# A change to a kernel

A Trainium2 kernel in raw Bass. Each change is traced through the code before it is run; then its result is given, and at the end why.

## The inputs

From the reference program:

~~~python
D_MODEL = 1024
BATCH = 1
SEQ = 256
DEPTH = 2
N_ATTN = (DEPTH + 1) // 2
N_LRU = DEPTH // 2
N_DENSE = (DEPTH + 1) // 2
N_MOE = DEPTH // 2
N_HEADS = 8
HEAD_DIM = D_MODEL // N_HEADS // 2
V_DIM = 2 * HEAD_DIM
Q_BLOCK = 128
SCALE = HEAD_DIM ** -0.5
NEG_INF = -1e30
NUM_BUCKETS = 32
MAX_EXACT = NUM_BUCKETS // 2
MAX_DISTANCE = 128
D_RNN = 1280
N_LRU_BLOCKS = 10
LRU_BLOCK = D_RNN // N_LRU_BLOCKS
CONV_WIDTH = 4
LRU_C = 8.0
D_FF = 2816
N_EXPERTS = 8
TOP_K = 2
D_FF_EXPERT = 3584
NORM_EPS = 1e-6
SUBLN_EPS = 1e-5
kernel_name = "hybrid_diffattn_rglru_moe"
~~~

The reference program's inputs, by name, type and shape:

~~~text
x: float32 [1, 256, 1024]
norm_mix: float32 [2, 1024]
norm_ffn: float32 [2, 1024]
norm_final: float32 [1024]
rel_bias: float32 [32, 8]
attn_w_qkv: float32 [1, 1024, 3072]
attn_w_o: float32 [1, 1024, 1024]
attn_lambda_q1: float32 [1, 64]
attn_lambda_k1: float32 [1, 64]
attn_lambda_q2: float32 [1, 64]
attn_lambda_k2: float32 [1, 64]
attn_subln: float32 [1, 128]
lru_w_in: float32 [1, 1024, 2560]
lru_conv_w: float32 [1, 4, 1280]
lru_conv_b: float32 [1, 1280]
lru_gate_a_w: float32 [1, 10, 128, 128]
lru_gate_a_b: float32 [1, 1280]
lru_gate_x_w: float32 [1, 10, 128, 128]
lru_gate_x_b: float32 [1, 1280]
lru_lambda: float32 [1, 1280]
lru_w_out: float32 [1, 1280, 1024]
ffn_w_gate: float32 [1, 1024, 2816]
ffn_w_up: float32 [1, 1024, 2816]
ffn_w_down: float32 [1, 2816, 1024]
moe_router: float32 [1, 1024, 8]
moe_w_gate: float32 [1, 8, 1024, 3584]
moe_w_up: float32 [1, 8, 1024, 3584]
moe_w_down: float32 [1, 8, 3584, 1024]
~~~

## The kernel

This version passes the check below. Parts that the changes do not touch are left out, as marked.

~~~python
import math
from contextlib import ExitStack
import numpy as np
import concourse.bass as bass
from concourse import mybir
F32 = mybir.dt.float32
F32R = mybir.dt.float32r
BF16 = mybir.dt.bfloat16
I32 = mybir.dt.int32
ALU = mybir.AluOpType
ACT = mybir.ActivationFunctionType
AX_X = mybir.AxisListType.X
P = 128
# ... lines 14 to 19 left out
def build_trunk(nc, x, norm_mix, norm_ffn, norm_final, rel_bias, w_qkv, w_o, lq1, lk1, lq2, lk2, subln,
                w_in, conv_w, conv_b, ga_w, ga_b, gx_w, gx_b, lam_p, w_out,
                f_gate, f_up, f_down, router, m_gate, m_up, m_down, out):
    _, S, D = x.shape
    NB = S // P
# ... lines 25 to 31 left out
    R = w_out.shape[1]
    RB = R // P
    FF = f_gate.shape[2]
    E = m_gate.shape[1]
# ... lines 36 to 41 left out
    XP = 3
# ... lines 43 to 128 left out
    with ExitStack() as ctx:
        def sb(name, shape, dt=F32):
            return ctx.enter_context(nc.sbuf_tensor(name, shape, dt))
        def sem(name):
            return ctx.enter_context(nc.semaphore(name))
        w_ring = sb("w_ring", [P, WR, PIECE])
        w_hi = sb("w_hi", [P, HR, PIECE], F32R)
        w_lo = sb("w_lo", [P, HR, PIECE], F32R)
        xres = sb("xres", [P, NB, D])
        hn = sb("hn", [P, NB, D])
        gain = sb("gain", [P, D])
        xt_hi = sb("xt_hi", [P, KC, S], F32R)
        xt_lo = sb("xt_lo", [P, KC, S], F32R)
        split = sb("split", [P, 6656], F32R)
        work = sb("work", [P, 10760])
        ident = sb("ident", [P, P])
        iota_s = sb("iota_s", [P, P])
        tri = sb("tri", [P, P], BF16)
        ones = sb("ones", [P, P], BF16)
        rw = sb("rw", [P, KC, E])
        small = sb("small", [P, 466])
# ... lines 150 to 173 left out
        combs = small[:, 276:276 + NB * (E + XP + 1)].rearrange("p (b n) -> p b n", b=NB)
# ... lines 175 to 185 left out
        member = small[:, 376:376 + 2 * NB].rearrange("p (b n) -> p b n", b=NB)
        slot_next = small[:, 380:382]
# ... lines 188 to 206 left out
        act_f = work[:, 0:1024].rearrange("p (b n) -> p b n", b=NB)
        aT_hi = split[:, 0:1024].rearrange("p (s t) -> p s t", s=4)
        aT_lo = split[:, 1024:2048].rearrange("p (s t) -> p s t", s=4)
        rt = work[:, 0:2560].rearrange("p (n t) -> p n t", n=RB)
        ix = work[:, 2560:5120].rearrange("p (n t) -> p n t", n=RB)
        ra = work[:, 5120:7680].rearrange("p (n t) -> p n t", n=RB)
        gate = work[:, 0:2560].rearrange("p (n t) -> p n t", n=RB)
        wga = work[:, 7680:8960].rearrange("p (n e) -> p n e", n=RB)
        wgx = work[:, 8960:10240].rearrange("p (n e) -> p n e", n=RB)
        hs = work[:, 7680:10240].rearrange("p (n t) -> p n t", n=RB)
        xb = work[:, 10240:10240 + 2 * 259].rearrange("p (n t) -> p n t", n=2)
        xc = hn[:, 0, :].rearrange("p (j n t) -> p j n t", j=2, n=2)
        ig = hn[:, 1, 512:1024].rearrange("p (n t) -> p n t", n=2)
        root_row = hn[:, 1, 0:S]
        yT_hi = split[:, 0:2560].rearrange("p (n t) -> p n t", n=RB)
        yT_lo = split[:, 2560:5120].rearrange("p (n t) -> p n t", n=RB)
        act_e = work[:, 0:WIDE]
        xtf = work[:, 0:2048] .rearrange("p (c t) -> p c t", c=KC)
        rt_b = [work[:, 2048 + 16 * k:2064 + 16 * k].rearrange("p (b e) -> p b e", b=NB) for k in range(12)]
        H_PARTS = ((0, slice(0, 1024)), (1, slice(0, 512)), (1, slice(512, 1024)))
        y_hi = split[:, 4096:5120]
        y_lo = split[:, 5120:6144]
        onehot = split[:, 6144:6400].rearrange("p (b s) -> p b s", b=NB)
        onehotT = split[:, 6400:6656]
        eT_hi = [split[:, 2048 * k:2048 * k + 1024].rearrange("p (s t) -> p s t", s=8) for k in range(2)]
        eT_lo = [split[:, 2048 * k + 1024:2048 * k + 2048].rearrange("p (s t) -> p s t", s=8) for k in range(2)]
        fetched = work[:, 8704:9728]
        row_squares = work[:, 8704:9728]
        pair = work[:, 2240:2368].rearrange("p (b e f) -> p b e f", b=NB, e=E)
        above = work[:, 2368:2496].rearrange("p (b e f) -> p b e f", b=NB, e=E)
        bound = work[:, 2496:2560].rearrange("p (e f) -> p e f", e=E)
        slot_root = small[:, 388:389]
        squares = work[:, 0:2048].rearrange("p (b n) -> p b n", b=NB)
        y_rows = work[:, 9728:10752]
        x_ring = work[:, 2560:2560 + XR * PIECE].rearrange("p (k n) -> p k n", k=XR)
        def land(n):
            s = land_slot(n)
            return x_ring[:, s, :] if s < XR else w_ring[:, s - XR, :]
# ... lines 245 to 250 stand in the diff
        GATE_BANKS = (6, 7, 1, 0, 5)
        LG, POS = 2, 3
        X_BANKS = (2, 3, 4, 5)
        O_BANKS = (3, 6, 3, 4)
        L_BANKS = (1, 2, 3, 4)
        ROOTS = 5
        G_MIX1, G_FFN0, G_FFN1 = KC, 2 * KC, 3 * KC
        landed = [sem(f"landed{s}") for s in range(XR + WR)]
        hi_ready, lo_ready, piece_used = sem("hi_ready"), sem("lo_ready"), sem("piece_used")
        in_x, in_table = [sem(f"in_x{b}") for b in range(NB)], sem("in_table")
        in_small, in_gain, in_lru, in_rel, rel_out = (sem("in_small"), sem("in_gain"),
                                                            sem("in_lru"), sem("in_rel"), sem("rel_out"))
        consts, late_consts = sem("consts"), sem("late_consts")
        dve_link, act_link, pool_link = sem("dve_link"), sem("act_link"), sem("pool_link")
        x_ready, sq_ready, var_ready, root_ready, hn_ready = (sem("x_ready"), sem("sq_ready"), sem("var_ready"),
                                                              sem("root_ready"), sem("hn_ready"))
        xt_ps, xt_hi_ok, xt_lo_ok = sem("xt_ps"), sem("xt_hi_ok"), sem("xt_lo_ok")
        prm_ps, prm_ok, rel_row_ok = sem("prm_ps"), sem("prm_ok"), sem("rel_row_ok")
        in_rows, sub_ok, osq_ok = sem("in_rows"), sem("sub_ok"), sem("osq_ok")
        lam_dot, lam_exp, decay_exp, decay_in = sem("lam_dot"), sem("lam_exp"), sem("decay_exp"), sem("decay_in")
        q_out, k_out, v_out_a, v_out_d = sem("q_out"), sem("k_out"), sem("v_out_a"), sem("v_out_d")
        s_done, masked, exp_done, probs = sem("s_done"), sem("masked"), sem("exp_done"), sem("probs")
        t_done, aT_ok, o_done = sem("t_done"), sem("aT_ok"), sem("o_done")
        ovar, oroot, on_ready = sem("ovar"), sem("oroot"), sem("on_ready")
        fs, fa, ft, fh, fl = sem("f_silu"), sem("f_act"), sem("f_tr"), sem("f_hi"), sem("f_lo")
        xb_zero, gexp_in, gexp_ok = sem("xb_zero"), sem("gexp_in"), sem("gexp_ok")
        cur_ok = sem("cur_ok")
        xb_ok, xc_ok, ri_ps, ri_ok, ix_ok = sem("xb_ok"), sem("xc_ok"), sem("ri_ps"), sem("ri_ok"), sem("ix_ok")
        a_ok = sem("a_ok")
        t_ok, sqt_ok, gelu_ok, y_ok, yh_ok, yl_ok = (sem("t_ok"), sem("sqt_ok"), sem("gelu_ok"), sem("y_ok"),
                                                     sem("yh_ok"), sem("yl_ok"))
        xtf_a, xtf_d, log_ps, sel_ok, pos_ps, route_ok = (sem("xtf_a"), sem("xtf_d"), sem("log_ps"), sem("sel_ok"),
                                                          sem("pos_ps"), sem("route_ok"))
        dl_ok, de_ok = sem("dl_ok"), sem("de_ok")
        oh_ok, oht_ps, oht_ok = sem("oh_ok"), sem("oht_ps"), sem("oht_ok")
        gat_ps, gat_hi, gat_lo = sem("gat_ps"), sem("gat_hi"), sem("gat_lo")
        es_ok, ea_ok, et_ps, eh_ok, el_ok = sem("es_ok"), sem("ea_ok"), sem("et_ps"), sem("eh_ok"), sem("el_ok")
        ys_hi, ys_lo, sc_ps, sc_ok, out_done = sem("ys_hi"), sem("ys_lo"), sem("sc_ps"), sem("sc_ok"), sem("out_done")
        member_ok, slot_ps, slot_ok, ys_ok = sem("member_ok"), sem("slot_ps"), sem("slot_ok"), sem("ys_ok")
        slot_link, col_ok, y_done = sem("slot_link"), sem("col_ok"), sem("y_done")
        last_ok = sem("last_ok")
        rows_in_h, rows_in_x, x_back = sem("rows_in_h"), sem("rows_in_x"), sem("x_back")
        pool_go = sem("pool_go")
        xg_ok, out_ok = sem("xg_ok"), sem("out_ok")
        hn_b1 = sem("hn_b1")
        w1_hi, w1_lo = sem("w1_hi"), sem("w1_lo")
        sroot_ps, sroot_ok = sem("sroot_ps"), sem("sroot_ok")
        root_ps, gate_raw, ixs_ok = sem("root_ps"), sem("gate_raw"), sem("ixs_ok")
        in_w0, w0_hi, w0_lo, rel_scaled = sem("in_w0"), sem("w0_hi"), sem("w0_lo"), sem("rel_scaled")
        in_g, g_ps, gcol_ok, rw_ok = sem("in_g"), sem("g_ps"), sem("gcol_ok"), sem("rw_ok")
        sum_ps, rstd_ok, hcol_lo = sem("sum_ps"), sem("rstd_ok"), sem("hcol_lo")
        INIT = 32
        block = ctx.enter_context(nc.Block())
        @block.sync
        def _(sp):
            for b in range(NB):
                sp.dma_start(xres[:, b, :], x[0, b * P:(b + 1) * P, :]).then_inc(in_x[b], 16)
            def load(n, src, uses=0):
                if n >= WR:
                    sp.wait_ge(lo_ready, uses * PASS + (n - land_back(n) + 1))
                dst = land(n)[:, 0:src.shape[1] * src.shape[2]]
                sp.dma_start(dst.rearrange("p (c n) -> p c n", c=src.shape[1]), src).then_inc(landed[land_slot(n)], 16)
            for part in range(2):
                sp.dma_start(land(0)[:, 1024 * part:1024 * part + 1024].rearrange("p (c n) -> p c n", c=4),
                             static[0][:, 4 * part:4 * part + 4, :]).then_inc(landed[land_slot(0)] if part else in_w0, 16)
            for n in range(1, WR):
                load(n, static[n])
            for n in range(WR, P_MOE):
                if n == P_IN - 3:
                    sp.wait_ge(on_ready, 4)
                    sp.dma_start(gain[:, :], norm_ffn[1:2, :].to_broadcast([P, D])).then_inc(in_gain, 16)
                    sp.dma_start(wga, ga_w[0].rearrange("n d e -> d n e")).then_inc(in_lru, 16)
                    sp.dma_start(wgx, gx_w[0].rearrange("n d e -> d n e")).then_inc(in_lru, 16)
                load(n, static[n])
            sp.wait_ge(y_ok, 4)
            with nc.sync.Fori(0, E) as p:
                for j, src in enumerate(expert_pieces(p)):
                    load(P_MOE + j, src, uses=p)
            sp.wait_ge(hn_ready, 3)
            sp.dma_start(gain[:, :], norm_final.rearrange("(a n) -> a n", a=1).to_broadcast([P, D])).then_inc(in_gain, 16)
            sp.wait_ge(route_ok, 1)
            total = nc.sync.value_load(passes.bitcast(I32), min_val=E, max_val=E + XP)
            with nc.sync.If(total > E):
                with nc.sync.Fori(E, total) as p:
                    e = nc.sync.value_load(small[0:1, bass.ds(p + (312 - E), 1)].bitcast(I32), min_val=0,
# ... lines 336 to 346 left out
        def _(pool):
# ... lines 348 to 376 left out
            skew = bass.AP(rel_scratch.tensor, 0, [[1, P], [3 * P, HEADS], [1, S]])
            pool.dma_start(bias, skew).then_inc(in_rel, 16)
            nc.gpsimd.affine_select(out=tri[:, :], in_=tri[:, :], compare_op=ALU.is_ge, fill=1.0,
                                    base=0, pattern=[[-1, P]], channel_multiplier=1).then_inc(late_consts, 1)
            nc.gpsimd.memset(ones[:, :], 1.0).then_inc(late_consts, 1)
            nc.gpsimd.iota(iota_s[:, :], pattern=[[1, P]], base=0, channel_multiplier=0,
                           allow_small_or_imprecise_dtypes=True).then_inc(late_consts, 1)
            nc.gpsimd.iota(iota_e, pattern=[[1, E]], base=0, channel_multiplier=0,
                           allow_small_or_imprecise_dtypes=True).then_inc(late_consts, 1)
            for b in range(NB):
                nc.gpsimd.iota(member[:, b, 0:1], pattern=[[1, 1]], base=1 + P * b, channel_multiplier=1,
                               allow_small_or_imprecise_dtypes=True).then_inc(late_consts, 1)
            nc.gpsimd.iota(spare_row, pattern=[[1, 1]], base=1 + S, channel_multiplier=1,
                           allow_small_or_imprecise_dtypes=True).then_inc(late_consts, 1)
# ... lines 391 to 406 left out
            def fetch(p):
                pool.wait_ge(slot_ok, p + 2)
                nc.gpsimd.sem_inc(pool_go, 1)
                nc.gpsimd.indirect_dma_start(out=fetched, out_offset=None, in_=h_rows[:, :],
                                             in_offset=bass.IndirectOffsetOnAxis(ap=fetch_rows, axis=0),
                                             ).then_inc(rows_in_h, 16)
            def add_back(p):
# ... lines 414 to 417 left out
                nc.gpsimd.indirect_dma_start(out=x_rows[:, :],
                                             out_offset=bass.IndirectOffsetOnAxis(ap=add_rows, axis=0),
                                             in_=y_rows, in_offset=None, compute_op=ALU.add).then_inc(rows_in_x, 16)
# ... lines 421 to 435 left out
        def _(act):
# ... lines 437 to 465 left out
            def xt_gain(g, chunks, banks, count):
                for c in chunks:
                    act.wait_ge(xt_ps, count + c + 1)
# ... lines 469 to 474 left out
            def xt_sub(count, banks, c0):
                for j, b in enumerate(banks):
                    act.wait_ge(xt_ps, count + j + 1)
# ... lines 478 to 781 left out
        def _(dve):
# ... lines 783 to 785 left out
            def link(ins):
                links[0] += 1
                ins.then_inc(dve_link, 1)
                dve.wait_ge(dve_link, links[0])
            def lo_upto(n):
                while done[0] <= n:
                    k = done[0]
                    dve.wait_ge(hi_ready, k + 1)
                    V.tensor_tensor(w_lo[:, half_slot(k), :], land(k), w_hi[:, half_slot(k), :].bitcast(F32),
                                    ALU.subtract).then_inc(lo_ready, 1)
                    done[0] += 1
            def rsqrt(out, var, root_of, tmp, last=None):
# ... lines 798 to 800 left out
                if last is None:
                    link(V.scalar_tensor_tensor(out, tmp, 1.5, out, ALU.add, ALU.mult))
                else:
                    V.scalar_tensor_tensor(out, tmp, 1.5, out, ALU.add, ALU.mult).then_inc(rstd_ok, 1)
                    dve.wait_ge(rstd_ok, last)
            def variance(t):
                dve.wait_ge(sq_ready, 2 * t + 2)
                V.tensor_scalar(nt, ss, 1.0 / D, 1e-6, ALU.mult, ALU.add).then_inc(var_ready, 1)
# ... lines 809 to 819 left out
            def xt_gain(g, chunks, banks, count):
                for c in chunks:
                    dve.wait_ge(xt_hi_ok, count + c + 1)
                    o = 256 * (c // len(banks))
                    V.scalar_tensor_tensor(xt_lo[:, c, :], ps[:, banks[c % len(banks)], o:o + 256],
                                           gcol[:, g + c:g + c + 1], xt_hi[:, c, :].bitcast(F32),
                                           ALU.mult, ALU.subtract).then_inc(xt_lo_ok, 1)
            def xt_sub(count, banks, c0):
                for j, b in enumerate(banks):
                    dve.wait_ge(xt_hi_ok, count + j + 1)
                    chunks = slice(c0 + 2 * j, c0 + 2 * j + 2)
                    V.scalar_tensor_tensor(xt_lo[:, chunks, :].rearrange("p c t -> p (c t)"), ps[:, b, :], sub_col,
                                           xt_hi[:, chunks, :].rearrange("p c t -> p (c t)").bitcast(F32),
                                           ALU.mult, ALU.subtract).then_inc(xt_lo_ok, 1)
            def mask(h):
# ... lines 835 to 839 left out
                for c in range(2):
                    for b in range(2):
                        n0, n1 = 256 * (1 - b), 256 + 128 * (1 - b)
                        k = 2 * c + b
                        V.tensor_tensor_reduce(out=ex[:, h % 2, c, n0:n1], in0=ps[:, 4 + c, n0:n1],
                                               in1=bias[:, h, P * (b + 1) - 1::-1], scale=-SCALE, scalar=3e38, op0=ALU.add,
                                               op1=ALU.min, accum_out=mx[:, h % 2, k:k + 1]).then_inc(masked, 1)
            def mix(h):
# ... lines 848 to 851 left out
                V.scalar_tensor_tensor(e[:, 0, 0:256], e[:, 1, 0:256], m[:, 1:2], e[:, 0, 0:256], ALU.mult, ALU.add)
                V.scalar_tensor_tensor(e[:, 0, 256:384], e[:, 1, 256:384], m[:, 0:1], e[:, 0, 256:384],
                                       ALU.mult, ALU.add).then_inc(probs, 1)
# ... lines 855 to 860 left out
            def head_norm(k):
# ... lines 862 to 867 left out
                for j in range(2):
                    dve.wait_ge(osq_ok, 2 * k + j + 1)
                    link(V.tensor_reduce(st(2)[:, 4 * j:4 * j + 4], o_sq[:, 4 * j:4 * j + 4, :], axis=AX_X, op=ALU.add))
                link(V.scalar_tensor_tensor(st(0), st(2), 1.0 / VD, st(3), ALU.mult, ALU.mult))
                V.tensor_scalar(st(0), st(0), 1e-5, None, ALU.add).then_inc(ovar, 1)
# ... lines 873 to 880 left out
            def add_to_x(bank, b, half):
                xs = xres[:, b, 512 * half:512 * half + 512]
                V.tensor_tensor(xs, xs, ps[:, bank, :], ALU.add).then_inc(x_ready, 1)
            def second_lo(m):
                dve.wait_ge(hi_ready if m else w1_hi, 1 + m)
                V.tensor_tensor(head_cols(w_lo[:, half_slot(1), :], m), head_cols(land(1), m),
                                head_cols(w_hi[:, half_slot(1), :].bitcast(F32), m),
                                ALU.subtract).then_inc(lo_ready if m else w1_lo, 1)
            def first_lo(part):
                o = slice(1024 * part, 1024 * part + 1024)
                dve.wait_ge(hi_ready if part else w0_hi, 1)
                V.tensor_tensor(w_lo[:, half_slot(0), o], land(0)[:, o], w_hi[:, half_slot(0), o].bitcast(F32),
                                ALU.subtract).then_inc(lo_ready if part else w0_lo, 1)
# ... lines 894 to 897 left out
            V.tensor_scalar(nt, ss, 1.0 / D, 1e-6, ALU.mult, ALU.add).then_inc(var_ready, 1)
# ... lines 899 to 918 left out
            for k in range(2):
                V.tensor_tensor_reduce(out=lamj, in0=lamv[:, 2 * k, :], in1=lamv[:, 2 * k + 1, :], scale=1.0, scalar=0.0,
                                       op0=ALU.mult, op1=ALU.add, accum_out=lam_e[:, k:k + 1]).then_inc(lam_dot, 1)
# ... lines 922 to 925 left out
            link(V.scalar_tensor_tensor(neg_lam, lam_e[:, 1:2], -LAM_INIT, lam_e[:, 0:1], ALU.add, ALU.subtract))
# ... lines 927 to 979 left out
            def aT_split_lo(k, subs):
                dve.wait_ge(fh, k + 1)
                b = k % 2
                V.tensor_tensor(aT_lo[:, 0:subs, P * b:P * b + P],
                                ps[:, 2 + b, 0:P * subs].rearrange("p (s t) -> p s t", s=subs),
                                aT_hi[:, 0:subs, P * b:P * b + P].bitcast(F32), ALU.subtract).then_inc(fl, 1)
            def decay_rates():
                dve.wait_ge(de_ok, 1)
                link(V.tensor_scalar(lt[:, 2, :], lt[:, 1, :], 2.0, None, ALU.add))
# ... lines 989 to 992 left out
                for k in range(15, 1, -2):
                    link(V.scalar_tensor_tensor(lt[:, 3, :], lt[:, 3, :], 1.0 / k, lt[:, 2, :], ALU.add, ALU.mult))
                link(V.scalar_tensor_tensor(lt[:, 3, :], lt[:, 3, :], 1.0, lt[:, 1, :], ALU.add, ALU.mult))
                link(V.tensor_scalar(lt[:, 4, :], lamp, -1.0, 0.0, ALU.mult, ALU.max))
                link(V.scalar_tensor_tensor(lt[:, 4, :], lt[:, 3, :], 2.0, lt[:, 4, :], ALU.mult, ALU.add))
# ... lines 998 to 1040 left out
            for j in range(RB // 2):
# ... lines 1042 to 1052 left out
                for m in range(2):
                    b = 2 * j + m
                    V.tensor_scalar(xc[:, j % 2, m, :], xb[:, m, 3:3 + S], cvw[:, 3, b:b + 1], cvb[:, b:b + 1],
                                    ALU.mult, ALU.add).then_inc(dve_link, 1)
                links[0] += 2
                dve.wait_ge(dve_link, links[0])
                for tap in range(3):
                    for m in range(2):
                        b = 2 * j + m
                        ins = V.scalar_tensor_tensor(xc[:, j % 2, m, :], xb[:, m, tap:tap + S], cvw[:, tap, b:b + 1],
                                                     xc[:, j % 2, m, :], ALU.mult, ALU.add)
# ... lines 1064 to 1072 left out
            def inputs(g):
                n0, n1 = g * RB // 2, (g + 1) * RB // 2
                dve.wait_ge(a_ok, n1)
                link(V.scalar_tensor_tensor(ix[:, n0:n1, :], ra[:, n0:n1, :], 1.0, ix[:, n0:n1, :], ALU.add, ALU.mult))
            def scans(n0, n1):
                for n in range(n0, n1):
                    V.tensor_tensor_scan(hs[:, n, :], ra[:, n, :], ix[:, n, :], 0.0, ALU.mult,
                                         ALU.add).then_inc(dve_link, 1)
# ... lines 1081 to 1086 left out
            def y_low(j):
                dve.wait_ge(yh_ok, j + 1)
                V.tensor_tensor(yT_lo[:, 2 * j:2 * j + 2, :], gate[:, 2 * j:2 * j + 2, :],
                                yT_hi[:, 2 * j:2 * j + 2, :].bitcast(F32), ALU.subtract).then_inc(yl_ok, 1)
# ... lines 1091 to 1123 left out
            dve.wait_ge(late_consts, 7)
# ... lines 1125 to 1154 left out
            link(V.tensor_tensor(pair, lg.unsqueeze(2).to_broadcast([P, NB, E, E]),
                                 lg.unsqueeze(3).to_broadcast([P, NB, E, E]), ALU.subtract))
            link(V.tensor_tensor(above, pair, bound.unsqueeze(1).to_broadcast([P, NB, E, E]), ALU.is_gt))
            link(V.tensor_reduce(rank, above, axis=AX_X, op=ALU.add))
# ... lines 1159 to 1161 left out
            link(V.scalar_tensor_tensor(tmp, ps[:, POS, 0:NB * E].rearrange("p (b e) -> p b e", b=NB), 1.0, sel,
                                        ALU.add, ALU.mult))
            for b in range(NB):
                V.tensor_scalar(onehot[:, b, :], iota_s[:, :], 1.0, tmp[:, b, 0:1], ALU.add,
# ... lines 1166 to 1169 left out
            behind(V.tensor_scalar(slots[:, :, 0:E], tmp, -1.0, None, ALU.add))
            link(V.tensor_scalar(oh1, rank, 0.5, None, ALU.is_lt))
            for j, b in enumerate((M0, M1)):
                dve.wait_ge(gat_hi, j + 1)
                V.tensor_tensor(xt_lo[:, 4 * j:4 * j + 4, 0:P], ps[:, b, :].rearrange("p (c t) -> p c t", c=4),
                                xt_hi[:, 4 * j:4 * j + 4, 0:P].bitcast(F32), ALU.subtract).then_inc(gat_lo, 1)
            inverse_root(3)
            link(V.tensor_tensor(oh2, sel, oh1, ALU.subtract))
            link(V.tensor_tensor(delta, oh2, oh1, ALU.subtract))
            link(V.tensor_tensor(delta, delta, lg, ALU.mult))
            link(V.tensor_reduce(diff, delta, axis=AX_X, op=ALU.add))
            V.tensor_tensor(diff, diff, rstd.unsqueeze(2), ALU.mult).then_inc(gexp_in, 1)
            lo_upto(P_MOE + HR - 1)
            dve.wait_ge(sroot_ps, 1)
            V.tensor_copy(slot_root, ps[:, D0 + 1, 0:1]).then_inc(sroot_ok, 1)
            dve.wait_ge(hcol_lo, 1)
            def gate_weights():
                dve.wait_ge(gexp_ok, 1)
                link(V.tensor_scalar(g1, e2, 1.0, None, ALU.add))
                link(V.reciprocal(g1, g1))
                link(V.tensor_tensor(g2, e2, g1, ALU.mult))
                link(V.tensor_tensor(oh1, oh1, bc(g1), ALU.mult))
                link(V.tensor_tensor(oh2, oh2, bc(g2), ALU.mult))
                link(V.tensor_tensor(comb, oh1, oh2, ALU.add))
                link(V.tensor_copy(combs[:, :, 0:E], comb))
                link(V.tensor_tensor_scan(ranks, rt_b[9][:, 0, :], counts, 0.0, ALU.mult, ALU.add))
                V.tensor_scalar(last_pass.bitcast(I32), ranks[0:1, E - 1:E], float(E - 1), None, ALU.add).then_inc(last_ok, 1)
                link(V.tensor_scalar(passes.bitcast(I32), ranks[0:1, E - 1:E], float(E), None, ALU.add))
            def further_pass(k):
                link(V.scalar_tensor_tensor(pick, ranks, float(k + 1), counts, ALU.is_equal, ALU.mult))
                link(V.tensor_tensor(tmp, slots[:, :, 0:E], over_blocks(pick), ALU.mult))
                link(V.tensor_reduce(mi, tmp, axis=AX_X, op=ALU.add))
                link(V.tensor_scalar(slots[:, :, E + k:E + k + 1], mi, float(-P), None, ALU.add))
                link(V.tensor_tensor(tmp, comb, over_blocks(pick), ALU.mult))
                link(V.tensor_reduce(combs[:, :, E + k:E + k + 1], tmp, axis=AX_X, op=ALU.add))
                link(V.tensor_tensor(pick, pick, iota_e, ALU.mult))
                link(V.tensor_reduce(m1[:, 0, :], pick, axis=AX_X, op=ALU.add))
                ins = V.tensor_copy(extra[:, k:k + 1].bitcast(I32), m1[0:1, 0, :])
                if k == XP - 1:
                    ins.then_inc(route_ok, 1)
# ... lines 1210 to 1215 stand in the diff
                    if first and j < HR:
                        return
                    n = P_MOE + j
                    dve.wait_ge(hi_ready, p * PASS + (n + 1))
                    V.tensor_tensor(w_lo[:, half_slot(n), :], land(n), w_hi[:, half_slot(n), :].bitcast(F32),
                                    ALU.subtract).then_inc(lo_ready, 1)
                def lo_run(a, b):
                    for j in range(a, b + 1):
                        lo(j)
                def eT_split_lo(i):
                    dve.wait_ge(eh_ok, p * EC + (i + 1))
                    n = WIDTHS[i] // P
                    V.tensor_tensor(eT_lo[i % 2][:, 0:n, :].rearrange("p s t -> p (s t)"),
                                    ps[:, TB:TB + n // 4, :].rearrange("p a n -> p (a n)"),
                                    eT_hi[i % 2][:, 0:n, :].rearrange("p s t -> p (s t)").bitcast(F32),
                                    ALU.subtract).then_inc(el_ok, 1)
                def gated(i):
                    n = WIDTHS[i]
                    dve.wait_ge(piece_used, p * PASS + (P_MOE + PLACE["up", i] + COUNT[i]))
                    dve.wait_ge(es_ok, p * EC + (i + 1))
                    up = ps[:, UB:UB + n // 512, :].rearrange("p a n -> p (a n)")
                    if first:
                        dve.wait_ge(sroot_ok, 1)
                        V.scalar_tensor_tensor(act_e[:, 0:n], up, slot_root, act_e[:, 0:n], ALU.mult, ALU.mult).then_inc(ea_ok, 1)
                    else:
                        V.tensor_tensor(act_e[:, 0:n], act_e[:, 0:n], up, ALU.mult).then_inc(ea_ok, 1)
# ... lines 1242 to 1257 stand in the diff
                if first:
                    slots_in(D0, p + 1)
                lo_run(9, 9)
                if not first:
                    dve.wait_ge(ys_ok, p)
                    dve.wait_ge(rows_in_x, p * 16 + INIT)
# ... lines 1264 to 1270 stand in the diff
                        V.tensor_scalar(onehot[:, b, :], iota_s[:, :], g_cur[:, b:b + 1], None,
                                        ALU.is_equal).then_inc(oh_ok, 1)
                lo_run(10, 12)
                eT_split_lo(0)
                lo_run(13, 14)
                gated(1)
                lo_run(15, 17)
                if final:
                    dve.wait_ge(oht_ps, 1)
                    V.tensor_copy(onehotT, ps[:, TB, 0:S]).then_inc(oht_ok, 1)
                else:
                    slots_in(TB, p + 2)
                lo_run(18, 19)
                if first:
                    further_pass(0)
                lo_run(20, 22)
                eT_split_lo(1)
                lo_run(23, 24)
                gated(2)
                lo_run(25, 27)
                if first:
                    further_pass(1)
                lo_run(28, 32)
                if first:
                    further_pass(2)
                lo_run(33, 33)
                eT_split_lo(2)
                lo_run(34, 36)
                gated(3)
                lo_run(37, 38)
                eT_split_lo(3)
                lo_run(39, 40)
                if not final:
                    for j, b in enumerate((GB + 1, UB + 1)):
                        dve.wait_ge(gat_hi, p * 2 + (2 + j + 1))
                        V.tensor_tensor(xt_lo[:, 4 * j:4 * j + 4, 0:P], ps[:, b, :].rearrange("p (c t) -> p c t", c=4),
                                        xt_hi[:, 4 * j:4 * j + 4, 0:P].bitcast(F32), ALU.subtract).then_inc(gat_lo, 1)
                lo_run(41, 41)
            expert(0)
# ... lines 1310 to 1316 left out
            for half in range(2):
                o = slice(512 * half, 512 * half + 512)
                dve.wait_ge(ys_hi, half + 1)
                V.scalar_tensor_tensor(y_lo[:, o], ps[:, D0 + half, :], slot_cur[:, 1:2], y_hi[:, o].bitcast(F32),
                                       ALU.mult, ALU.subtract).then_inc(ys_lo, 1)
                if half == 0:
                    dve.wait_ge(x_back, 16)
                for b in range(NB):
                    dve.wait_ge(sc_ps, NB * half + b + 1)
                    V.tensor_tensor(xres[:, b, o], xres[:, b, o], ps[:, NB * half + b, :], ALU.add).then_inc(sc_ok, 1)
            dve.wait_ge(sq_ready, 2 * 4 + 4)
            V.scalar_tensor_tensor(nt.unsqueeze(2), ss4[:, :, 0:1], 1e-6, ss4[:, :, 1:2], ALU.add,
                                   ALU.add).then_inc(var_ready, 1)
# ... lines 1330 to 1337 left out
        def _(pe):
            T = nc.tensor
            def mm3(acc, xh, xl, wh, wl, start, stop, weights_stay=False):
                terms = ((xh, wh), (xl, wh), (xh, wl))
                for k, (a, b) in enumerate(terms):
                    stationary, moving = (b, a) if weights_stay else (a, b)
                    ins = T.matmul(acc, stationary, moving, start=start and k == 0, stop=stop and k == 2)
# ... lines 1345 to 1386 left out
            def transpose_x(chunks, banks=X_BANKS):
                for c in chunks:
                    for b in range(NB):
                        o = 256 * (c // 4) + P * b
                        ins = T.transpose(ps[:, banks[c % 4], o:o + P], xres[:, b, P * c:P * c + P], ident[:, :])
                    ins.then_inc(xt_ps, 1)
            def transpose_block(b, chunks, banks):
                each = len(chunks) // len(banks)
                for k, c in enumerate(chunks):
                    o = P * (k % each)
                    ins = T.transpose(ps[:, banks[k // each], o:o + P], xres[:, b, P * c:P * c + P], ident[:, :])
                ins.then_inc(xt_ps, 1)
            def transpose_o(k, banks):
                for j, bank in enumerate(banks):
                    pe.wait_ge(on_ready, 2 * k + j + 1)
                    for n in range(4):
                        ins = T.transpose(ps[:, bank, P * n:P * n + P], o_pair[:, 2 * k + j, P * n:P * n + P], ident[:, :])
                    ins.then_inc(xt_ps, 1)
            def keep_warm(bank, n):
                for _ in range(n):
                    T.matmul(ps[:, bank, :], xt_hi[:, 0, 0:P], xt_hi[:, 0:2, :], start=True, stop=True)
            def scores(h):
# ... lines 1409 to 1412 left out
                for c in range(2):
                    rows = slice(HD * c, HD * c + HD)
                    T.matmul(ps[:, 4 + c, 0:256], qT[rows, h, P:S], kT[rows, h, 0:S], start=True, stop=True)
                    ins = T.matmul(ps[:, 4 + c, 256:384], qT[rows, h, 0:P], kT[rows, h, 0:P], start=True, stop=True)
                ins.then_inc(s_done, 1)
            def turn(h):
# ... lines 1419 to 1421 left out
                for k in range(3):
                    ins = T.transpose(ps[:, 2, P * k:P * k + P], ex[:, h % 2, 0, P * k:P * k + P], ident[:, :])
                ins.then_inc(t_done, 1)
            def values(h):
# ... lines 1426 to 1428 left out
                T.matmul(ps[:, bank, o:o + P], a[:, 256:384], v[:, 0, e], start=True, stop=True)
                T.matmul(ps[:, bank, o + P:o + 2 * P], a[:, 0:128], v[:, 0, e], start=True, stop=False)
                T.matmul(ps[:, bank, o + P:o + 2 * P], a[:, 128:256], v[:, 1, e], start=False, stop=True).then_inc(o_done, 1)
            pe.wait_ge(consts, 1)
            for _ in range(10):
                T.matmul(ps[:, 0, 0:P], ident[:, :], ident[:, :], start=True, stop=True)
            pe.wait_ge(in_g, 48)
            T.transpose(ps[:, 6, 0:4 * KC + 1], g_rows, ident[0:4 * KC + 1, 0:4 * KC + 1]).then_inc(g_ps, 1)
            for _ in range(8):
                T.matmul(ps[:, 0, 0:P], ident[:, :], ident[:, :], start=True, stop=True)
            for b in range(NB):
# ... lines 1440 to 1442 left out
                for c in range(KC):
                    ins = T.transpose(ps[:, c, P * b:P * b + P], hn[:, b, P * c:P * c + P], ident[:, :])
# ... lines 1445 to 1475 left out
            T.transpose(ps[:, 7, 0:8 * RB], rows_in[0:8 * RB, :], ident[0:8 * RB, 0:8 * RB]).then_inc(prm_ps, 1)
# ... lines 1477 to 1534 left out
            def turn_chunk(i, subs):
                for b in range(NB):
                    pe.wait_ge(fa, 2 * i + b + 1)
                    for s in range(subs):
                        ins = T.transpose(ps[:, 2 + b, P * s:P * s + P], act_f[:, b, P * s:P * s + P], ident[:, :])
# ... lines 1540 to 1597 left out
            for b in range(NB):
                ins = T.matmul(ps[:, ROOTS, P * b:P * b + P], rstd[:, b:b + 1].to_broadcast([P, P]), ident[:, :],
# ... lines 1600 to 1602 left out
            def gates(j):
# ... lines 1604 to 1606 left out
                for m in range(2):
                    for w, bank in ((wga, 2), (wgx, 3)):
                        ins = T.matmul(ps[:, bank, 256 * m:256 * m + 256], w[:, 2 * j + m, :], xc[:, j % 2, m, :],
# ... lines 1610 to 1636 left out
            def logits(b, chunks):
                for c in chunks:
                    ins = T.matmul(ps[:, LG, E * b:E * b + E], xtf[:, c, P * b:P * b + P], rw[:, c, :],
# ... lines 1640 to 1649 left out
            transpose_block(0, range(KC), (0, 1))
            down_bank(P_MOE - 1, 4, 2, yT_hi, yT_lo, last, False)
            pe.wait_ge(rw_ok, 1)
            pe.wait_ge(xtf_a, 1)
            pe.wait_ge(xtf_d, 1)
            logits(0, range(KC))
            pe.wait_ge(x_ready, 11)
            transpose_block(1, range(4), (6,))
            down_bank(P_MOE - 1, 5, 3, yT_hi, yT_lo, last, True)
            pe.wait_ge(xtf_a, 2)
            logits(1, range(4))
            pe.wait_ge(x_ready, 12)
            transpose_block(1, range(4, KC), (7, 0))
            keep_warm(1, 2)
            pe.wait_ge(xtf_a, 3)
            pe.wait_ge(xtf_d, 2)
            logits(1, range(4, KC)).then_inc(log_ps, 1)
            keep_warm(0, 6)
            pe.wait_ge(late_consts, 7)
            pe.wait_ge(sel_ok, 1)
            T.matmul(ps[:, POS, 0:E], tri[:, :], sel16[:, 0, :], start=True, stop=True)
            T.matmul(ps[:, POS, E:2 * E], ones[:, :], sel16[:, 0, :], start=True, stop=False)
            T.matmul(ps[:, POS, E:2 * E], tri[:, :], sel16[:, 1, :], start=False, stop=True)
            T.matmul(ps[:, POS, 2 * E:3 * E], ones[:, :], sel16[:, 0, :], start=True, stop=False)
            T.matmul(ps[:, POS, 2 * E:3 * E], ones[:, :], sel16[:, 1, :], start=False, stop=True).then_inc(pos_ps, 1)
            keep_warm(0, 3)
            def gather(bank, j):
                for m in range(4):
                    c = 4 * j + m
                    for b in range(NB):
                        ins = T.matmul(ps[:, bank, P * m:P * m + P], hn[:, b, P * c:P * c + P],
                                       onehot[:, b, :].bitcast(F32), start=b == 0, stop=b == NB - 1)
                ins.then_inc(gat_ps, 2)
            def scatter(half):
                o = slice(512 * half, 512 * half + 512)
                pe.wait_ge(ys_lo, half + 1)
                for b in range(NB):
                    T.matmul(ps[:, NB * half + b, :], onehotT[:, P * b:P * b + P], y_hi[:, o], start=True, stop=False)
                    T.matmul(ps[:, NB * half + b, :], onehotT[:, P * b:P * b + P], y_lo[:, o], start=False,
# ... lines 1689 to 1695 stand in the diff
            pe.wait_ge(oh_ok, 2)
            gather(M0, 0)
            gather(M1, 1)
            pe.wait_ge(hcol_lo, 1)
            def expert(p, final=False):
                first = isinstance(p, int)
                def slot(j):
                    n = P_MOE + j
                    pe.wait_ge(lo_ready, p * PASS + (n + 1))
                    return w_hi[:, half_slot(n), :], w_lo[:, half_slot(n), :]
                def columns(stage, i, bank, gathered=False):
                    n, m = COUNT[i], WIDTHS[i] // 512
                    k = KC // n
                    for q in range(n):
                        if gathered:
                            pe.wait_ge(gat_hi, p * 2 + (q + 1))
                            pe.wait_ge(gat_lo, p * 2 + (q + 1))
                        wh, wl = (w.rearrange("p (c n) -> p c n", c=k) for w in slot(PLACE[stage, i] + q))
                        for c in range(k):
                            for half in range(m):
                                o = slice(512 * half, 512 * half + 512)
                                ins = mm3(ps[:, bank + half, :], xt_hi[:, k * q + c, 0:P], xt_lo[:, k * q + c, 0:P],
                                          wh[:, c, o], wl[:, c, o], (q, c) == (0, 0), (q, c) == (n - 1, k - 1))
                        ins.then_inc(piece_used, 1)
                def down_e(i, a, b):
                    for q in range(a, b):
                        wh, wl = (w.rearrange("p (s n) -> p s n", s=2) for w in slot(PLACE["down", i] + q))
                        for m in range(2):
                            for half in range(2):
                                o = slice(512 * half, 512 * half + 512)
                                ins = mm3(ps[:, D0 + half, :], eT_hi[i % 2][:, 2 * q + m, :], eT_lo[i % 2][:, 2 * q + m, :],
                                          wh[:, m, o], wl[:, m, o], (i, q, m) == (0, 0, 0),
                                          (i, q, m) == (EC - 1, COUNT[i] - 1, 1))
                        ins.then_inc(piece_used, 1)
                def down_last(q, half):
                    n = PLACE["down", EC - 1] + q
                    wh, wl = (w.rearrange("p (s n) -> p s n", s=2) for w in slot(n))
                    o = slice(512 * half, 512 * half + 512)
                    last = q == COUNT[EC - 1] - 1
                    for m in range(2):
                        ins = mm3(ps[:, D0 + half, :], eT_hi[(EC - 1) % 2][:, 2 * q + m, :],
                                  eT_lo[(EC - 1) % 2][:, 2 * q + m, :], wh[:, m, o], wl[:, m, o], False, last and m == 1)
                    if last:
                        ins.then_inc(y_done, 1)
                def turn_e(i):
                    pe.wait_ge(ea_ok, p * EC + (i + 1))
                    for m in range(WIDTHS[i] // P):
                        ins = T.transpose(ps[:, TB + m // 4, P * (m % 4):P * (m % 4) + P], act_e[:, P * m:P * m + P],
                                          ident[:, :])
                    ins.then_inc(et_ps, 1)
                if not first:
                    pe.wait_ge(es_ok, p * EC)
                columns("gate", 0, GB, True)
                if first:
                    pe.wait_ge(rstd_ok, 4)
                    for b in range(NB):
                        ins = T.matmul(ps[:, D0 + 1, 0:1], onehot[:, b, :].bitcast(F32), rstd[:, b:b + 1],
                                       start=b == 0, stop=b == NB - 1)
                    ins.then_inc(sroot_ps, 1)
                columns("up", 0, UB)
                pe.wait_ge(es_ok, p * EC + 1)
                columns("gate", 1, GB)
                if first:
                    pe.wait_ge(member_ok, 1)
                    slot_tokens(D0)
                turn_e(0)
# ... lines 1762 to 1768 stand in the diff
                if final:
                    for b in range(NB):
                        ins = T.transpose(ps[:, TB, P * b:P * b + P], onehot[:, b, :].bitcast(F32), ident[:, :])
                    ins.then_inc(oht_ps, 1)
                else:
                    pe.wait_ge(member_ok, p + 2)
                    pe.wait_ge(oh_ok, p * 2 + 4)
                    slot_tokens(TB)
                pe.wait_ge(es_ok, p * EC + 2)
                columns("gate", 2, GB)
                if final:
                    pe.wait_ge(oht_ok, 1)
                else:
                    pe.wait_ge(slot_ok, p + 2)
                turn_e(1)
                columns("up", 2, UB)
                pe.wait_ge(el_ok, p * EC + 2)
                down_e(1, 0, COUNT[1])
                pe.wait_ge(es_ok, p * EC + 3)
                columns("gate", 3, GB)
                turn_e(2)
                columns("up", 3, UB)
                pe.wait_ge(el_ok, p * EC + 3)
                down_e(2, 0, 2)
                turn_e(3)
                if final:
                    down_e(2, 2, COUNT[2])
                    pe.wait_ge(el_ok, p * EC + 4)
                    for q, half in ((0, 0), (1, 0), (0, 1), (2, 0), (1, 1), (3, 0), (2, 1)):
                        down_last(q, half)
                    scatter(0)
                    down_last(3, 1)
                    return
                pe.wait_ge(rows_in_h, p * 16 + (INIT + 16))
                for j, bank in enumerate((GB + 1, UB + 1)):
                    for m in range(4):
                        c = 4 * j + m
                        ins = T.transpose(ps[:, bank, P * m:P * m + P], fetched[:, P * c:P * c + P], ident[:, :])
                    ins.then_inc(gat_ps, 1)
# ... lines 1808 to 1813 left out
            last = T.value_load(last_pass.bitcast(I32), min_val=E - 1, max_val=E + XP - 1)
            with T.Fori(1, last) as p:
# ... lines 1816 to 1838 left out
~~~

## The check

Each version is built for the chip and then run in the instruction-level simulator with its race detector on. The run must end, and the outputs must be finite and agree with the reference within bounds. A version can fail by a data race, a semaphore race, a deadlock, NaN or inf, wrong values, a read of memory that it has not written, or a refusal by the build. The simulator fills memory that was never written with NaN and refuses most reads of bytes that still belong to an earlier tile. The race detector takes semaphore waits and drains, with what follows from them, as order. Queue order serves between TensorE's matmuls and transposes, except in the row-tile case below; on another engine it does not order a compute instruction's write after an earlier compute instruction's read, whatever the distance. It also counts as data races, when nothing orders them, two engines on one PSUM bank and 32-partition quadrant, reads included; two matmuls from different row tiles of one tiling mode into one bank and quadrant; and two Pool instructions in which different Q7 cores both read or both write the same 16 partitions, the cores being counted from each operand's start partition. A wait on an engine's compute instruction covers its earlier compute instructions. Most reads of SBUF or PSUM bytes last written under another tensor's name are refused, padding included.

## Change 1, to the kernel above

~~~diff
--- before.py
+++ after.py
@@ -245,6 +245,7 @@
         def head_cols(w, m):
             return w.rearrange("p (c n) -> p c n", c=KC)[:, :, P * m:P * m + P]
         sel16 = sb("sel16", [P, NB, E], BF16)
+        member_r = sb("member_r", [P, NB, 4], F32R)
         ps = ctx.enter_context(nc.psum_tensor("ps", [P, 8, 512], F32))
         GB, UB, TB, D0 = 0, 2, 4, 6
         M0, M1 = 4, 5
@@ -1210,6 +1211,9 @@
                 else:
                     link(ins)
             V.memset(combs[:, :, E + XP:E + XP + 1], 0.0)
+            def weights_of(column):
+                link(V.tensor_copy(member_r[:, :, 1:2], column))
+                V.tensor_tensor(member_r[:, :, 2:3], column, member_r[:, :, 1:2].bitcast(F32), ALU.subtract).then_inc(member_ok, 1)
             def expert(p, final=False):
                 first = isinstance(p, int)
                 def lo(j):
@@ -1242,16 +1246,21 @@
                 def slots_in(bank, count):
                     dve.wait_ge(slot_ps, count)
                     V.tensor_scalar(spare, ps[:, bank, 0:1], 0.0, spare_row, ALU.is_equal, ALU.mult).then_inc(slot_link, 1)
-                    dve.wait_ge(slot_link, 3 * count - 2)
+                    dve.wait_ge(slot_link, 4 * count - 3)
                     V.scalar_tensor_tensor(slot_next[:, 0:1], ps[:, bank, 0:1], -1.0, spare, ALU.add,
                                            ALU.add).then_inc(slot_link, 1)
                     V.tensor_copy(slot_next[:, 1:2], ps[:, bank, 1:2]).then_inc(slot_link, 1)
-                    dve.wait_ge(slot_link, 3 * count)
+                    dve.wait_ge(slot_link, 4 * count - 1)
+                    V.tensor_tensor(slot_next[:, 1:2], slot_next[:, 1:2], ps[:, bank, 2:3], ALU.add).then_inc(slot_link, 1)
+                    dve.wait_ge(slot_link, 4 * count)
                     V.tensor_copy(fetch_rows, slot_next[:, 0:1]).then_inc(slot_ok, 1)
                 lo_run(0, 3)
                 if first:
                     gate_weights()
-                    V.tensor_copy(member[:, :, 1:2], combs[:, :, 0:1]).then_inc(member_ok, 1)
+                    dve.wait_ge(late_consts, 7)
+                    V.tensor_copy(member_r[:, :, 0:1], member[:, :, 0:1])
+                    V.memset(member_r[:, :, 3:4].bitcast(F32), 0.0)
+                    weights_of(combs[:, :, 0:1])
                 lo_run(4, 6)
                 gated(0)
                 lo_run(7, 8)
@@ -1264,7 +1273,7 @@
                 V.tensor_copy(slot_cur, slot_next)
                 V.tensor_copy(add_rows, slot_next[:, 0:1]).then_inc(cur_ok, 1)
                 if not final:
-                    V.tensor_copy(member[:, :, 1:2], combs[:, :, bass.ds(p + 1, 1)]).then_inc(member_ok, 1)
+                    weights_of(combs[:, :, bass.ds(p + 1, 1)])
                     V.tensor_copy(g_cur.unsqueeze(2), slots[:, :, bass.ds(p + 1, 1)]).then_inc(col_ok, 1)
                     dve.wait_ge(col_ok, p + 1)
                     for b in range(NB):
@@ -1689,7 +1698,7 @@
                              stop=True).then_inc(sc_ps, 1)
             def slot_tokens(bank):
                 for b in range(NB):
-                    ins = T.matmul(ps[:, bank, 0:2], onehot[:, b, :].bitcast(F32), member[:, b, :],
+                    ins = T.matmul(ps[:, bank, 0:4], onehot[:, b, :], member_r[:, b, :],
                                    start=b == 0, stop=b == NB - 1)
                 ins.then_inc(slot_ps, 1)
             pe.wait_ge(xg_ok, 3)
@@ -1762,7 +1771,7 @@
                 columns("up", 1, UB)
                 pe.wait_ge(el_ok, p * EC + 1)
                 if first:
-                    pe.wait_ge(slot_link, 3)
+                    pe.wait_ge(slot_link, 4)
                 else:
                     pe.wait_ge(ys_ok, p)
                 down_e(0, 0, COUNT[0])
~~~

### Trace

**Step 1. The hunks in order.**
- Hunk 1 adds the SBUF tensor `member_r`, [128, 2, 4] F32R, 32 bytes a partition.
- Hunk 2 adds `weights_of(column)`: a linked copy into column 1, then a subtract into column 2 that increments `member_ok`.
- Hunk 3 gives `slots_in` a fourth `slot_link` increment, which adds PSUM column 2 to `slot_next[:, 1:2]`. On the first expert it fills columns 0 and 3 and calls `weights_of`.
- Hunk 4 replaces the per-pass copy into `member` by `weights_of(combs[:, :, bass.ds(p + 1, 1)])`.
- Hunk 5 makes `slot_tokens` an F32R matmul with four output columns.
- Hunk 6 raises PE's `slot_link` wait from 3 to 4.

**Step 2. Space.** The buffers with printed sizes (`work` 43040, `split` 26624, `xres`, `hn`, `xt_hi` and `xt_lo` 8192 each, `gain` 4096, the small ones about 3.7 KB) come to about 110 KB. `WR` and `HR` are on omitted lines, so the total cannot be formed. Growth is 32 bytes and nothing printed makes that critical.

**Step 3. Who writes `member_r` before its first read?** On the first expert, column 0 comes from `V.tensor_copy(member_r[:, :, 0:1], member[:, :, 0:1])`. This follows `dve.wait_ge(late_consts, 7)`. The printed Pool increments are select, ones, two iotas, two member iotas and `spare_row`: 1+1+1+1+2+1 = 7, so the iota bytes have landed. Column 3 comes from the memset, column 1 from the linked copy and column 2 from the subtract. The subtract increments `member_ok`, PE waits for 1 before `slot_tokens(D0)`, and a wait on an engine's compute instruction covers its earlier compute instructions. All four columns are written and ordered before that read.

**Step 4. Operands and values of the matmul.** `onehot[:, b, :]` is a slice of `split`, which is F32R, and `member_r` is F32R, so the two operands match. Output is four fp32 columns in one bank, two matmuls with `start` at b = 0 and `stop` at b = 1. Ids are small integers and the one-hot is 0 or 1. The weight is split into a rounded part and its remainder, as the kernel does for its weight pieces. The sum of columns 1 and 2 therefore restores nearly the full weight. Column 3 is written through an F32 bitcast. The Trainium skill does not say whether a float32r operand must be produced under that dtype; zero is exact in either format, so the value is safe and only a builder check could object.

**Step 5. `slot_link` arithmetic.** Call count = 1: the first instruction gives 1 and the wait is 4·1−3 = 1. The next two give 3 and the wait is 3. The add gives 4 and the wait is 4. Count = 2 (TB, still expert 0): 5, wait 5; 7, wait 7; 8, wait 8. Count = 3 (loop p = 1): 9, wait 9; 11, 11; 12, 12. A middle trip p = 4 has count 6: 21, 23, 24. Each wait equals the number of increments issued by then. These waits carry `count`, hence p, so they move with the loop.

**Step 6. PSUM banks.** Does the added read of `ps[:, bank, 2:3]` collide with PE? In D0, PE's next write is `down_e(0, ...)`, now behind `pe.wait_ge(slot_link, 4)`, the increment of the new add, which is the last D0 read of that call. In TB, `turn_e(1)` follows `pe.wait_ge(slot_ok, p + 2)`, incremented by an instruction behind the add. The add has one PSUM input and one SBUF input, which the PSUM page allows on VectorE. No collision.

**Step 7. Does rewriting `member_r` overtake PE's read?** Before expert 0's second `weights_of`, the DVE has passed `dve.wait_ge(slot_ps, 1)` in `slots_in(D0, 1)`. Before trip p's `weights_of`, the previous pass's `slots_in(TB, p + 1)` waited for `slot_ps` p + 1. The earlier `slot_tokens` has finished reading each time. `member_ok` also counts properly: 1 and 2 in expert 0, then p + 2 in trip p, matching PE's `pe.wait_ge(member_ok, p + 2)`.

**Step 8. The wait inside `weights_of` on repeated trips.** The lines are:
`links[0] += 1`, `ins.then_inc(dve_link, 1)`, `dve.wait_ge(dve_link, links[0])`.
`links[0]` is a Python number, fixed when the body is traced. Hunk 4 puts this call under `if not final`, which is the branch taken by the middle passes. PE runs those as `with T.Fori(1, last) as p`, `last` being loaded at run time between 7 and 10. The DVE's own loop line is omitted, but `expert` distinguishes a Python integer from other p and uses `bass.ds(p + 1, 1)` and `dve.wait_ge(col_ok, p + 1)`, so its body is traced with a runtime p as well.

Let N be `links[0]` after that trace.
- Expert 0: both calls are traced separately with Python integers; each wait names its own increment.
- Trip p = 1: `dve_link` stands at N − 1, the copy raises it to N, and the wait for N holds the subtract back. Ordered.
- Trip p = 2: `dve_link` already stands at N. The copy will raise it to N + 1, but the wait is still for N and passes at once.
- Last trip, p = 6 when `last` is 7: `dve_link` stands at N + 4 at least and the wait for N again holds nothing.

**Step 9. What that leaves unordered.** From trip 2 on, the copy writes `member_r[:, :, 1:2]` and the very next instruction reads `member_r[:, :, 1:2].bitcast(F32)` as its second input. No other wait stands between them. The VectorE page states that the DRAIN does not make a same-engine read-after-write safe without a semaphore, and queue order serves only TensorE in this check. The write and read are therefore an unordered pair on the same SBUF bytes.

Do the other in-loop dependences hide the same thing? `slots_in` uses `count`, `col_ok` uses p + 1, and `gate_weights` and `further_pass`, which do use `link`, stand under `if first`. No other printed line of the looped body uses `link`, so nothing else advances or repairs the count. Code after the loop that uses `link` would also wait for values already passed, a second, later symptom.

**Step 10. Can it show first as something else?** The wait is satisfied, never starved, so no deadlock. Only DVE instructions printed here increment `dve_link`, in queue order, so a semaphore race is less natural than the missing data order. With sequential execution the values would be right, so wrong numbers are less likely than the detector's report.

**Step 11. Weighing.** Slot counts, banks and initial writes close. The static link inside the runtime loop does not: at least five of the six or more loop trips run the subtract with nothing ordering it behind its copy. This occurs on every schedule. A builder objection to the F32 memset into an F32R operand is only possible. The forecast is a data race on `member_r` column 1 in the loop's second trip.

Verdict before the run: it fails with a data race (chance of passing: 5 in 100).

### Result

The version failed with a data race.

~~~text
RaceCondition: Single-core race (core 0)
READ(member_r) without proper synchronization with prior op WRITE(member_r) which is DVE instruction #597, but this READ is only synchronized with DVE instructions through #589.
Prior Instruction I-3210 : DVE TensorCopy out=[dt.float32r@member_r_set+1:[[8, 128], [4, 2]]] in=[dt.float32@small_set:R[DVE_tmp_3215][[466, 128], [12, 2]]]  update:S[dve_link]++1
Current Instruction I-3218 : DVE TensorTensor wait:S[dve_link]>=165 out=[dt.float32r@member_r_set+2:[[8, 128], [4, 2]]] in=[dt.float32@small_set:R[DVE_tmp_3215][[466, 128], [12, 2]], dt.float32@member_r_set+1:[[8, 128], [4, 2]]] op=AluOpType.subtract  update:S[member_ok]++1
~~~

## Trying a fix

Steps 8 and 9 found this fault: #597 is the copy, the later TensorTensor the subtract, and 165 the frozen `links[0]`, here reaching only #589. A repair needs a threshold carrying `p`; one dedicated semaphore serves both calls and leaves `dve_link` alone in the loop.

~~~diff
--- before.py
+++ after.py
@@ -290,4 +290,5 @@
         member_ok, slot_ps, slot_ok, ys_ok = sem("member_ok"), sem("slot_ps"), sem("slot_ok"), sem("ys_ok")
         slot_link, col_ok, y_done = sem("slot_link"), sem("col_ok"), sem("y_done")
+        weight_hi = sem("weight_hi")
         last_ok = sem("last_ok")
         rows_in_h, rows_in_x, x_back = sem("rows_in_h"), sem("rows_in_x"), sem("x_back")
@@ -1212,6 +1213,7 @@
                     link(ins)
             V.memset(combs[:, :, E + XP:E + XP + 1], 0.0)
-            def weights_of(column):
-                link(V.tensor_copy(member_r[:, :, 1:2], column))
+            def weights_of(column, count):
+                V.tensor_copy(member_r[:, :, 1:2], column).then_inc(weight_hi, 1)
+                dve.wait_ge(weight_hi, count)
                 V.tensor_tensor(member_r[:, :, 2:3], column, member_r[:, :, 1:2].bitcast(F32), ALU.subtract).then_inc(member_ok, 1)
             def expert(p, final=False):
@@ -1261,5 +1263,5 @@
                     V.tensor_copy(member_r[:, :, 0:1], member[:, :, 0:1])
                     V.memset(member_r[:, :, 3:4].bitcast(F32), 0.0)
-                    weights_of(combs[:, :, 0:1])
+                    weights_of(combs[:, :, 0:1], 1)
                 lo_run(4, 6)
                 gated(0)
@@ -1274,5 +1276,5 @@
                 V.tensor_copy(add_rows, slot_next[:, 0:1]).then_inc(cur_ok, 1)
                 if not final:
-                    weights_of(combs[:, :, bass.ds(p + 1, 1)])
+                    weights_of(combs[:, :, bass.ds(p + 1, 1)], p + 2)
                     V.tensor_copy(g_cur.unsqueeze(2), slots[:, :, bass.ds(p + 1, 1)]).then_inc(col_ok, 1)
                     dve.wait_ge(col_ok, p + 1)
~~~

Expert 0 raises `weight_hi` to 1 and 2, and trip `p` raises it to `p + 2`, so every subtract waits for its own copy. The final pass skips the call, and later `link` counts become exact again. The next copy's overwrite of column 1 follows the `col_ok` and `slot_ps` waits. One more semaphore is needed, whose total rests partly on omitted lines; a precision or value fault hidden by the race remains the main risk. Chance of passing: 88 in 100.

The patched version passed the check.

The run confirms that the build accepts one more semaphore and that no fault behind the race shows. The patched version, which was not run on a chip, cures the fault: `p + 2` orders each copy before its subtract. It keeps the whole change, and printed code shows no other place to mend. That later `link` counts are exact again rests partly on left-out lines; no hunk was tested alone.

Two sentences written before that run go too far. The message names #589 as the last DVE instruction that the read is ordered behind, without saying which wait reaches it. The wait for 165 reaches no further than the copy of the loop's first trip, which lies more than forty `lo` subtracts before the next trip's copy, #597 or earlier. A threshold carrying `p` is one repair, not the only one: a drain between the copy and the subtract is also order in this check (not run).

## Why change 1 failed

The deciding rule comes from the check and the VectorE page: queue order does not make a DVE read after a DVE write safe. Before the change, one copy for each call wrote column 1 of `member` and no DVE instruction read it back. A chip could be harmed: the page measures stale reads in such sequences, though not for this pair, and a stale high part would spoil the two-column sum (not run).

The trace in hindsight. Steps 8 and 9 decided it, and both hold. Recounted: with `last` 7 the trips are p = 1 to 6, `dve_link` enters the last at N + 4, and five trips are unordered.

Step 8 inferred a runtime `p` without the left-out DVE loop line; the register operand in the message confirms it. Step 2 left the space total open, and step 4 left open a builder objection to the F32 memset into an F32R tensor. The patched version keeps both, so its build and run settle them for this check. The later symptom after the loop was not run.

To carry over. When a helper whose wait value is a Python counter is called in a body that a runtime loop repeats, run its wait for the second trip. On a semaphore that keeps rising, a fixed count holds nothing back from then on. The count must move with the loop, or another wait or a drain must give the order; otherwise whatever only that wait ordered, here a read after a write on VectorE, is left unordered.
